# A change to a kernel

A Trainium2 kernel in Tile. Each change is traced through the code before it is run; then its result is given, and at the end why.

## The inputs

From the reference program:

~~~python
D_MODEL = 1024
BATCH = 1
SEQ = 1024
DEPTH = 1
SSM_GROUP = 16
SSM_GROUPS = D_MODEL // 32
SSM_WIDTH = SSM_GROUP * SSM_GROUPS
SSM_STATE = 64
DT_MIN = 1e-3
DT_MAX = 1e-1
FOX_HEAD_DIM = 64
FOX_HEADS = D_MODEL // 128
FOX_WIDTH = FOX_HEADS * FOX_HEAD_DIM
Q_BLOCK = 128
MEM_LEN = 256
MEM_HEADS = 4
MEM_HEAD_DIM = 128
MEM_WIDTH = MEM_HEADS * MEM_HEAD_DIM
FFN_HIDDEN = -(-8 * D_MODEL // (3 * 256)) * 256
N_BRANCHES = 2
RMS_EPS = 1e-6
SPLIT_Q = SSM_WIDTH
SPLIT_K = SPLIT_Q + FOX_WIDTH
SPLIT_V = SPLIT_K + FOX_WIDTH
SPLIT_F = SPLIT_V + FOX_WIDTH
SPLIT_G = SPLIT_F + FOX_HEADS
IN_WIDTH = SPLIT_G + N_BRANCHES * D_MODEL
kernel_name = "hybrid_s5_fox_gated_block"
~~~

The reference program's inputs, by name, type and shape:

~~~text
x: float32 [1, 1024, 1024]
mem: float32 [1, 256, 1024]
norm_mix: float32 [1, 1024]
w_in: float32 [1, 1024, 4104]
b_forget: float32 [1, 8]
lam_re: float32 [1, 32, 64]
lam_im: float32 [1, 32, 64]
log_dt: float32 [1, 32]
b_re: float32 [1, 32, 64, 16]
b_im: float32 [1, 32, 64, 16]
c_re: float32 [1, 32, 16, 64]
c_im: float32 [1, 32, 16, 64]
d_skip: float32 [1, 512]
w_glu: float32 [1, 512, 2048]
w_fox_o: float32 [1, 512, 1024]
w_mix_out: float32 [1, 1024, 1024]
norm_mem_q: float32 [1, 1024]
norm_mem_kv: float32 [1, 1024]
w_mem_q: float32 [1, 1024, 512]
w_mem_kv: float32 [1, 1024, 1024]
w_mem_o: float32 [1, 512, 1024]
norm_ffn: float32 [1, 1024]
w_ffn_in: float32 [1, 1024, 5632]
w_ffn_out: float32 [1, 2816, 1024]
norm_final: float32 [1024]
~~~

## The kernel

This version passes the check below. Parts that the changes do not touch are left out, as marked.

~~~python
from collections import namedtuple
from contextlib import ExitStack, contextmanager, nullcontext
import concourse.bass as bass
import concourse.tile as tile
from concourse import mybir
from concourse.masks import make_identity
from concourse._compat import with_exitstack
F32 = mybir.dt.float32
# ... lines 9 to 14 stand in the diff
PSUM = bass.MemoryType.PSUM
DRAM = bass.MemoryType.DRAM
P = 128
D = 1024
L = 1024
NT = 8
GRP = 32
NH = 8
DH = 64
ML = 256
MH = 4
FH = 2816
EPS = 1e-6
SLOT = 1040
RAW = 1072
# ... lines 30 to 35 stand in the diff
X60 Fn Fm G0 F1 D2 F0 G1 D3 F2 D0 Qn F3 An Qm Bn Cn Am Sn Bm Q1 Cm Tn1 Sm Tn0 En10 En00 en10 Tm1 W2 en00 Em10 w2
Tm0 Q0 em10 Em00 A0 B0 em00 C0 W3 K2 S1 Q2 w3 T10 D4 S0 k2 T11 F6 W0 K3 j2 E110 w0 E111 Q3 D1 e110 e111 D5 E100 A1
K0 F5 B1 E101 e100 k3 e101 C1 W4 S2 Q6 w4 T00 T21 k0 T01 E000 D7 S3 W1 V0 e000 E010 w1 E011 E001 W5 D6 e001 e010
K1 F4 E210 e011 D8 E211 w5 Q5 F7 D9 e210 W7 e211 j3 T20 j0 k1 w7 V1 E200 E201 W6 e200 e201 Db j1 Da w6 Q4 T31 T30
A2 E310 B2 V2 E311 e310 E300 e311 E301 C2 W8 S5 e300 V3 e301 Q7 S4 w8 T40 v0 T41 E400 y0 T51 E401 U00 W9 e400 e401
A3 B3 C3 E510 w9 E511 v1 E410 Wb e510 e511 y1 T50 Z2 S6 E411 U10 E500 Z0 E501 wb Wa L0 e500 e501 wa S7 T60 U30
E600 e410 E601 e411 e600 e601 u10 u00 T70 u30 T71 E700 T61 E701 e700 U20 E710 e701 E610 e710 E711 L1 E611 e711
# ... lines 43 to 57 left out
def f32(ap):
    return ap.bitcast(F32)
class Act:
    def __init__(self, pool, tag, bufs, nk, n, kg=2, name="a"):
        self.kg, self.width = kg, D // kg
        def mk(s):
            return [[pool.tile([P, D], F32R, tag=tag, bufs=bufs, name=f"{name}{s}{k}_{h}")
# ... lines 65 to 67 left out
    def rhs(self, k, h):
        return tuple(t[k // self.kg][h][:, k % self.kg, :] for t in (self.hi, self.lo))
    def tok(self, k, t, nk=1):
        h, o = divmod(t * P, self.width)
        i = k % self.kg
        return tuple(a[k // self.kg][h][:, i:i + nk, o:o + P] if nk > 1 else a[k // self.kg][h][:, i, o:o + P]
                     for a in (self.hi, self.lo))
def weave(main, side, lead=0):
    n, m, done = len(main) - lead, len(side), 0
    for i, f in enumerate(main):
        f()
        want = m if i + 1 == len(main) else max(0, (i + 1 - lead) * m // max(n, 1))
        while done < want:
            side[done]()
            done += 1
class Shared:
# ... lines 84 to 92 stand in the diff
        self.tc, self.nc = tc, tc.nc
        nc = self.nc
        self.V, self.A, self.G, self.T, self.S = nc.vector, nc.scalar, nc.gpsimd, nc.tensor, nc.sync
        self.const = ctx.enter_context(tc.tile_pool(name="const", bufs=1))
        self.small = ctx.enter_context(tc.tile_pool(name="small", bufs=3))
        self.wpool = ctx.enter_context(tc.tile_pool(name="wpool", bufs=4))
        self.dram = ctx.enter_context(tc.tile_pool(name="dram", bufs=1, space=DRAM))
        self.psum = ctx.enter_context(tc.tile_pool(name="psum", bufs=2, space=PSUM))
        self.ident = self.const.tile([P, P], F32, name="ident")
        make_identity(nc, self.ident)
        self.mhalf = self.const.tile([P, 2], F32, name="mhalf")
# ... lines 104 to 124 stand in the diff
        raw = self.wpool.tile([P, RAW], F32, tag="raw", bufs=2, name="raw")
        for off, shape, src in pieces:
            n = shape[0] * shape[1]
            self.S.dma_start(raw[:, off:off + n].rearrange("p (k c) -> p k c", k=shape[0]), src)
        hi = self.wpool.tile([P, WSLOT], F32R, tag="whi", name="whi")
        lo = self.wpool.tile([P, WSLOT], F32R, tag="wlo", name="wlo")
        with self.behind(behind):
            self.split(hi[:, :cols], lo[:, :cols], raw[:, :cols], pool_lo)
        return hi, lo
    def wblock(self, w, k0, nk, c0, nc_, pool_lo=False, behind=None):
        src = w[k0 * P:(k0 + nk) * P, c0:c0 + nc_].rearrange("(k p) c -> p k c", p=P)
        hi, lo = self.wload([(0, (nk, nc_), src)], nk * nc_, pool_lo, behind)
        return tuple(t[:, :nk * nc_].rearrange("p (k c) -> p k c", k=nk) for t in (hi, lo))
    def mm3(self, ps, lh, ll, rh, rl, first, last):
        T = self.T
        T.matmul(ps, lh, rh, start=first, stop=False)
        T.matmul(ps, lh, rl, start=False, stop=False)
        T.matmul(ps, ll, rh, start=False, stop=last)
    def gemm_t(self, ps, wh, wl, act, h, nk, k0=0):
        for k in range(nk):
            rh, rl = act.rhs(k, h)
            self.mm3(ps, wh[:, k0 + k, :], wl[:, k0 + k, :], rh, rl, k == 0, k == nk - 1)
    def split(self, hi, lo, src, pool_lo=False):
        self.A.copy(hi, src)
        (self.G if pool_lo else self.V).tensor_sub(lo, src, f32(hi))
    def rstd(self, src):
        ss = self.small.tile([P, 2], F32, name="ss")
        for i in range(2):
            self.A.activation(self.junk, src[:, 512 * i:512 * i + 512], AF.Square, scale=1.0 / 32, accum_out=ss[:, i:i + 1])
        return self.rsqrt(ss, parts=2)
    def rsqrt(self, ms, pool=True, parts=1):
        V, n = self.V, ms.shape[-1] // parts
        v, ri, t = [self.small.tile([P, n], dt, name=f"{s}{n}") for s, dt in (("ms", F32), ("r0", I32), ("rt", F32))]
        r = f32(ri)
        if parts == 2:
            V.tensor_scalar(out=v, in0=ms[:, 0:1], scalar1=ms[:, 1:2], scalar2=EPS, op0=ALU.add, op1=ALU.add)
        else:
            V.tensor_scalar(out=v, in0=ms, scalar1=EPS, scalar2=None, op0=ALU.add)
# ... lines 163 to 166 left out
        for _ in range(1 if pool else 3):
# ... lines 168 to 172 left out
        gb = pool.tile([P, D], F32, tag="gbc", bufs=1, name="gbc")
        self.S.dma_start(gb, g.partition_broadcast(P))
        return gb
    def norm_scale(self, xs, src, r, gb, pool=False):
        if pool:
            self.A.activation(xs, src, AF.Copy, scale=r)
            self.G.tensor_mul(xs, xs, gb)
        else:
            self.V.scalar_tensor_tensor(out=xs, in0=src, scalar=r, in1=gb, op0=ALU.mult, op1=ALU.mult)
    def turn(self, xs, b, bank):
        ps = self.bank(bank)
        for k in range(4):
            self.T.transpose(ps[:, k * P:(k + 1) * P], xs[:, (4 * b + k) * P:(4 * b + k + 1) * P], self.ident)
        return ps
# ... lines 187 to 194 left out
        ps = self.bank("misc")
        one = self.ident.bitcast(BF16)
        for _ in range(n):
            self.T.matmul(ps[:, :2 * P], one[:, :P], one, start=True, stop=True)
    def exp_parts(self, tile_, X):
        V = self.V
        xc, k, r, p = [tile_(s) for s in ("xc", "k", "r", "p")]
        V.tensor_scalar(out=xc, in0=X, scalar1=-87.0, scalar2=88.0, op0=ALU.max, op1=ALU.min)
        V.tensor_scalar(out=k, in0=xc, scalar1=INV_LN2, scalar2=MAGIC, op0=ALU.mult, op1=ALU.add)
        V.tensor_scalar(out=k, in0=k, scalar1=-MAGIC, scalar2=None, op0=ALU.add)
        V.scalar_tensor_tensor(out=r, in0=k, scalar=-LN2_HI, in1=xc, op0=ALU.mult, op1=ALU.add)
        V.scalar_tensor_tensor(out=r, in0=k, scalar=-LN2_LO, in1=r, op0=ALU.mult, op1=ALU.add)
        V.tensor_scalar(out=p, in0=r, scalar1=EXP_C[0], scalar2=None, op0=ALU.mult)
# ... lines 208 to 210 left out
        V.tensor_scalar(out=ib, in0=k, scalar1=127.0, scalar2=8388608.0, op0=ALU.add, op1=ALU.mult)
        return p, f32(ib)
    def sincos(self, pool, X, n, tag):
        V = self.V
# ... lines 215 to 218 left out
        k, h, h2, s, c = tl("k"), tl("h"), tl("h2"), tl("s"), tl("c")
        V.tensor_scalar(out=k, in0=X, scalar1=INV_2PI, scalar2=MAGIC, op0=ALU.mult, op1=ALU.add)
        V.tensor_scalar(out=k, in0=k, scalar1=-MAGIC, scalar2=None, op0=ALU.add)
        V.scalar_tensor_tensor(out=h, in0=k, scalar=-TWO_PI_1, in1=X, op0=ALU.mult, op1=ALU.add)
        V.scalar_tensor_tensor(out=h, in0=k, scalar=-TWO_PI_2, in1=h, op0=ALU.mult, op1=ALU.add)
        V.scalar_tensor_tensor(out=h, in0=k, scalar=-TWO_PI_3, in1=h, op0=ALU.mult, op1=ALU.add)
        V.tensor_scalar(out=h, in0=h, scalar1=0.5, scalar2=None, op0=ALU.mult)
        V.tensor_mul(h2, h, h)
        V.tensor_scalar(out=s, in0=h2, scalar1=SIN_C[0], scalar2=None, op0=ALU.mult)
        for a in SIN_C[1:]:
            V.scalar_tensor_tensor(out=s, in0=s, scalar=a, in1=h2, op0=ALU.add, op1=ALU.mult)
        V.scalar_tensor_tensor(out=s, in0=s, scalar=1.0, in1=h, op0=ALU.add, op1=ALU.mult)
        V.tensor_scalar(out=c, in0=h2, scalar1=COS_C[0], scalar2=None, op0=ALU.mult)
        for a in COS_C[1:]:
            V.scalar_tensor_tensor(out=c, in0=c, scalar=a, in1=h2, op0=ALU.add, op1=ALU.mult)
        sn, cs = tl("sn"), tl("cs")
        V.scalar_tensor_tensor(out=sn, in0=c, scalar=1.0, in1=s, op0=ALU.add, op1=ALU.mult)
        V.tensor_scalar(out=sn, in0=sn, scalar1=2.0, scalar2=None, op0=ALU.mult)
        V.tensor_mul(cs, s, s)
        V.tensor_scalar(out=cs, in0=cs, scalar1=-2.0, scalar2=1.0, op0=ALU.mult, op1=ALU.add)
        return sn, cs, s
@with_exitstack
def hybrid_block_kernel(ctx: ExitStack, tc: tile.TileContext, x, mem, norm_mix, w_in, b_forget,
# ... lines 242 to 244 left out
    B = Block(ctx, tc)
    nc, V, A, G, T, S = B.nc, B.V, B.A, B.G, B.T, B.S
    small, const, ident = B.small, B.const, B.ident
# ... lines 248 to 250 left out
    w_ffn_in, w_ffn_out = w_ffn_in[0], w_ffn_out[0]
# ... lines 252 to 260 left out
    with tc.tile_pool(name="ssm", bufs=1) as sp:
        s5 = S5(B, sp, lam_re[0], lam_im[0], log_dt[0], b_re[0], b_im[0], c_re[0], c_im[0], d_skip[0])
        with tc.tile_pool(name="xin", bufs=1) as xp:
            stage_in(B, xp, s5, x, mem, norm_mix[0], norm_mem_kv[0], w_in, w_mem_kv, uT, u_d, kv_d)
        with tc.tile_pool(name="qp", bufs=1, reuse_waits="tile") as qp:
# ... lines 266 to 268 left out
    sh = Shared(ctx.enter_context(tc.tile_pool(name="sh", bufs=1, reuse_waits="tile")))
    wg_d = B.dram.tile([4, P, 2 * D], F32, name="wg_d")
    glu = Glu(B, sh, yT, wg_d, gate_d)
    with tc.tile_pool(name="fox", bufs=1, reuse_waits="tile") as fp:
        Fox(B, fp, sh, uT, w_in, b_forget[0], cum_d, rd_d, att_d).run(y_d, yT, aT, w_glu, wg_d,
                                                                       [f for j in range(4) for f in glu.values(j)])
    with tc.tile_pool(name="st2", bufs=1, reuse_waits="tile") as s2:
        stage_tail(B, big, s2, sh, x, glu, aT, gate_d, kv_d, w_fox_o, w_mix_out, norm_mem_q[0], w_mem_q,
                   w_mem_o, norm_ffn[0], w_ffn_in, w_ffn_out, norm_final, out)
def stage_in(B, xp, s5, x, mem, g_mix, g_kv, w_in, w_mem_kv, uT, u_d, kv_d):
    V, A, T, S, small = B.V, B.A, B.T, B.S, B.small
    junk = xp.tile([P, D], BF16, name="junk")
    mT = Act(xp, "mT", 4, 8, ML, kg=4, name="m")
    tiles, gain, ss, rs, raw, w, ps, us, kv, hi = {}, {}, {}, {}, {}, {}, {}, [], [], {}
# ... lines 283 to 286 left out
        tiles[t] = xtile()
# ... lines 288 to 291 left out
    def square(t):
        i = t if t < 0 else t // 2
        if i not in ss:
            ss[i] = small.tile([P, 1 if t < 0 else 2], F32, name="ss1" if t < 0 else "ss2", bufs=2 if t < 0 else 4)
        c = 0 if t < 0 else t % 2
        A.activation(junk, tiles[t], AF.Square, scale=1.0 / 32, accum_out=ss[i][:, c:c + 1])
    def root_start(i):
        n = 1 if i < 0 else 2
        v, ri, t_ = [small.tile([P, n], dt, name=f"{s}{n}") for s, dt in (("ms", F32), ("r0", I32), ("rt", F32))]
        V.tensor_scalar(out=v, in0=ss[i], scalar1=EPS, scalar2=None, op0=ALU.add)
# ... lines 302 to 304 left out
        B.G.tensor_tensor(out=rs[i], in0=hi["root", i][0], in1=B.mhalf[:, 0:1 if i < 0 else 2], op=ALU.pow)
# ... lines 306 to 308 left out
        V.scalar_tensor_tensor(out=t_, in0=t_, scalar=-0.5, in1=v, op0=ALU.mult, op1=ALU.mult)
        V.scalar_tensor_tensor(out=rs[i], in0=t_, scalar=1.5, in1=rs[i], op0=ALU.add, op1=ALU.mult)
    def scale(t):
        r = rs[t] if t < 0 else rs[t // 2][:, t % 2:t % 2 + 1]
        B.norm_scale(tiles[t], tiles[t], r, gain[0 if t < 0 else 1])
    def turn(t, b):
        ps[t, b] = B.turn(tiles[t], b, ("misc", "pv")[b])
# ... lines 316 to 319 left out
    def evac_hi(t, b, i):
        src, h_, _ = part(t, b, i)
# ... lines 322 to 325 left out
    def wget(i):
# ... lines 327 to 334 left out
        elif i % 3 == 2:
            raw[i] = xp.tile([P, D], F32, tag="xraw", bufs=1, name="xraw")
        else:
            raw[i] = B.wpool.tile([P, RAW], F32, tag="raw", bufs=2, name="raw")[:, :D]
# ... lines 339 to 346 left out
    def whi(i):
        hi["w", i] = [B.wpool.tile([P, WSLOT], F32R, tag=t_, name=t_)[:, :D] for t_ in ("whi", "wlo")]
        h_, _, src = wparts(i)
# ... lines 350 to 357 left out
    def half(kind, i):
        if not kv:
            kv.extend(xp.tile([P, D], F32R, tag="kv", bufs=4, name="kv") for _ in range(4))
        n, o = (ML, 0) if kind == "k" else (512, 2)
        cs = slice(i * n, (i + 1) * n)
        return ps[kind, i][:, :n], kv[o][:, cs], kv[o + 1][:, cs]
    def half_hi(kind, i):
        src, h_, _ = half(kind, i)
# ... lines 366 to 393 left out
    acts = {"F": (fetch, tile_), "G": (gains, num), "Q": (square, tile_), "A": (root_start, name), "B": (root_guess, name),
            "C": (root_end, name), "S": (scale, tile_), "T": (turn, tile_), "E": (evac_hi, tile_), "e": (evac_lo, tile_),
            "D": (wget, hexa), "W": (whi, hexa), "w": (wlo, lambda a: (int(a[0], 16), a[1:] == "g")),
            "K": (keys, num), "k": (half_hi, lambda a: ("k", int(a))), "j": (half_lo, lambda a: ("k", int(a))),
            "V": (values, num), "v": (half_hi, lambda a: ("v", int(a))), "y": (half_lo, lambda a: ("v", int(a))),
            "Z": (kv_store, num), "U": (ssm_in, num), "u": (ssm_out, num), "L": (s5.load, num), "X": (B.warm, lambda a: (int(a),))}
    with B.in_order():
        for step in ORDER_IN.split():
# ... lines 402 to 404 left out
        for _ in s5.prepare():
            pass
def stage_ssm(B, s5, qp, uT, w_in, gate_d, u_d, y_d):
    A, S = B.A, B.S
# ... lines 409 to 415 left out
        ps = B.bank()
# ... lines 417 to 443 left out
def stage_tail(B, big, s2, sh, x, glu, aT, gate_d, kv_d, w_fox_o, w_mix_out, g_mq, w_mem_q, w_mem_o, g_ffn,
               w_ffn_in, w_ffn_out, g_fin, out):
    nc, V, A, G, T, S, small, ident = B.nc, B.V, B.A, B.G, B.T, B.S, B.small, B.ident
    NS2 = 16
    def bslot(dt=F32, name="b"):
        return big.tile([P, D], dt, tag="big", name=name)
    def slot(dt=F32, name="t"):
        return s2.tile([P, D], dt, tag="t", bufs=NS2, name=name)
    tmp = sh.tmp
# ... lines 453 to 458 left out
    def fox_part(j):
# ... lines 460 to 464 left out
        for h in range(2):
# ... lines 466 to 472 left out
            B.split(mh, ml, sg[:, cs])
# ... lines 474 to 482 left out
    H = [bslot(name=f"h{t}") for t in range(NT)]
    gq = B.bcast_gain(s2, g_mq)
    u2 = Act(s2, "t", NS2, 8, L, name="u2")
    def gemm_n(ps, act, t, w, nk):
        for k in range(nk):
            ah, al = act.tok(k, t)
            B.mm3(ps, ah, al, w[0][k], w[1][k], k == 0, k == nk - 1)
    def wslots(src, pool_lo):
        nk = src.shape[0] // P
        raw = B.wpool.tile([P, RAW], F32, tag="raw", bufs=2, name="raw")[:, :D]
        S.dma_start(raw.rearrange("p (k c) -> p k c", k=nk), src.rearrange("(k p) c -> p k c", p=P))
        hl = bslot(F32R, "wbh"), bslot(F32R, "wbl")
        B.split(*hl, raw, pool_lo)
        return [t_.rearrange("p (k c) -> p k c", k=nk) for t_ in hl]
    def mix_weights(c):
        wm = ([], [])
        for kk in range(4):
            if c == 0:
                hl = B.wblock(w_mix_out, 2 * kk, 2, 0, 512)
            else:
                hl = wslots(w_mix_out[2 * kk * P:(2 * kk + 2) * P, 512:D], False)
            for w_, t_ in zip(wm, hl):
                w_ += [t_[:, 0, :], t_[:, 1, :]]
        return wm
    def mix(t, c, wm):
        cs = slice(512 * c, 512 * c + 512)
        ps = B.bank()
# ... lines 510 to 516 stand in the diff
    w_d = B.dram.tile([AHEAD_IN, 7, P, D], F32, name="w_d")
    pre = {}
    def ahead(j):
        def keep(n, t_):
            A.dma_start(w_d[j, n], f32(t_))
        def pair(n):
            hl = tmp("wph", F32R), tmp("wpl", F32R)
            return hl, [[t_[:, o:o + 512] for t_ in hl] for o in (0, 512)]
        def fetch():
            pre[j] = [tmp("wpr") for _ in range(2)]
            for r_, c in zip(pre[j], (0, FH)):
                S.dma_start(r_.rearrange("p (k c) -> p k c", k=8),
                            w_ffn_in[:, c + j * P:c + (j + 1) * P].rearrange("(k p) c -> p k c", p=P))
        def plain():
            hl, _ = pair(0)
            B.split(*hl, pre[j][0])
            for i, t_ in enumerate(hl):
                keep(i, t_)
        def sums():
            ra, rb = pre[j]
            b22 = rb[:, 512:]
            hl, (w5, w6) = pair(2)
            V.tensor_add(ra[:, 512:], ra[:, 512:], b22)
            V.tensor_add(ra[:, :512], ra[:, :512], rb[:, :512])
            V.tensor_add(rb[:, :512], rb[:, :512], b22)
            B.split(*w5, ra[:, :512])
            V.tensor_add(ra[:, 512:], ra[:, 512:], ra[:, :512])
            V.tensor_add(ra[:, :512], ra[:, :512], b22)
            B.split(*w6, ra[:, :512])
            for i, t_ in enumerate(hl):
                keep(2 + i, t_)
        def seventh():
            e_ = tmp("wph", F32R)
            B.split(e_[:, :512], e_[:, 512:], pre[j][1][:, :512])
            keep(4, e_)
        def rest():
            ra, rb = pre.pop(j)
            hl, (w3, w4) = pair(5)
            B.split(*w3, rb[:, 512:])
# ... lines 556 to 562 left out
    weave(mixes, [f for j in range(AHEAD_IN) for f in ahead(j)], 4)
# ... lines 564 to 569 left out
        ps = B.bank()
        B.gemm_t(ps, *wq[h], u2, hf, 8)
        B.split(*qT.rhs(h, hf), ps)
    weave([lambda h=h: mem_q(h, 0) for h in range(MH)], [lambda t=t: norm(t, gq, u2) for t in range(4, 8)])
    kth, ktl, vh, vl = [slot(F32R, "kv") for _ in range(4)]
    gf = B.bcast_gain(s2, g_ffn)
    sc = float(DH * 2) ** -0.5
    pts, oT, pes = {}, {}, {}
    def mem_scores(hf, b, tt):
        t = 4 * hf + tt
        pe = sh.half("pe")
        mx = small.tile([P, 2], F32, name="mx")
        sm = small.tile([P, 2], F32, name="sm")
        ps = B.bank("mm")
        for i in range(2):
            h = 2 * b + i
            qh, ql = qT.tok(h, t)
            B.mm3(ps[:, i * ML:(i + 1) * ML], qh, ql, kth[:, h * ML:(h + 1) * ML], ktl[:, h * ML:(h + 1) * ML],
                  True, True)
        V.tensor_reduce(out=mx, in_=ps.rearrange("p (h k) -> p h k", h=2), axis=AX.X, op=ALU.max)
        V.tensor_scalar(out=mx, in0=mx, scalar1=-sc, scalar2=None, op0=ALU.mult)
        for i in range(2):
            A.activation(pe[:, i * ML:(i + 1) * ML], ps[:, i * ML:(i + 1) * ML], AF.Exp, bias=mx[:, i:i + 1],
                         scale=sc, accum_out=sm[:, i:i + 1])
        V.reciprocal(sm, sm)
        pev = pe.rearrange("p (h k) -> p h k", h=2)
        G.tensor_tensor(out=pev, in0=pev, in1=sm.unsqueeze(2).to_broadcast([P, 2, ML]), op=ALU.mult)
        pes[hf, b, tt] = pe
    def mem_turn(hf, b, tt):
        pe = pes.pop((hf, b, tt))
        if tt == 0:
            pts[b] = [(tmp("pth", F32R), tmp("ptl", F32R)) for _ in range(2)]
        pt = B.bank("misc")
        for i in range(4):
            T.transpose(pt[:, i * P:(i + 1) * P], pe[:, i * P:(i + 1) * P], ident)
        for i in range(2):
            hi, lo = [p_.rearrange("p (k c) -> p k c", k=2)[:, :, tt * P:(tt + 1) * P] for p_ in pts[b][i]]
            B.split(hi, lo, pt[:, 2 * i * P:2 * (i + 1) * P].rearrange("p (k c) -> p k c", k=2))
    def mem_values(hf, b):
        if b == 0:
            oT[hf] = [[(bslot if hf else slot)(F32R, n) for _ in range(2)] for n in ("oh", "ol")]
        oh, ol = oT[hf]
        for i in range(2):
            ps = B.bank("pv")
            for kt in range(2):
                cs = slice(kt * 512 + (2 * b + i) * P, kt * 512 + (2 * b + i + 1) * P)
# ... lines 616 to 631 stand in the diff
        for i in range(len(steps) + 1):
            if i < len(steps):
                fs.append(lambda s=steps[i]: mem_scores(hf, *s))
            if i > 0:
                fs.append(lambda s=steps[i - 1]: mem_turn(hf, *s))
                if steps[i - 1][1] == 3:
                    fs.append(lambda b=steps[i - 1][0]: mem_values(hf, b))
        return fs
    for i, s_ in enumerate((kth, ktl, vh, vl)):
        S.dma_start(f32(s_), kv_d[i])
    weave([lambda h=h: mem_q(h, 1) for h in range(MH)], cross(0))
    NF = FH // P
    h_d = B.dram.tile([NT, P, D], F32, name="h_d")
    x_d = B.dram.tile([4, P, D], F32, name="x_d")
    r_d = B.dram.tile([4, P, D], F32, name="r_d")
    comb = {}
    def blocks(name, mk):
        if name not in comb:
            comb[name] = [[mk(F32R, f"{name}{s}").rearrange("p (k c) -> p k c", k=2) for _ in range(2)] for s in "hl"]
        return comb[name]
    def put(name, mk, i, src, neg=False):
        hi_, lo_ = blocks(name, mk)
        for kk in range(2):
            sv = src[:, kk * 256:(kk + 1) * 256].rearrange("p (k c) -> p k c", k=2)
            hi, lo = [a[kk][:, :, i * P:(i + 1) * P] for a in (hi_, lo_)]
            if neg:
                A.activation(hi, sv, AF.Copy, scale=-1.0)
# ... lines 659 to 701 stand in the diff
            return slot(F32R, "wh0"), slot(F32R, "wl0")
        return [B.wpool.tile([P, WSLOT], F32R, tag=t_, name=t_)[:, :D] for t_ in ("whi", "wlo")]
    def w_kept(j, n, t_):
# ... lines 705 to 717 stand in the diff
        b_, e_ = wpair(j), slot(F32R, "we")
        if j < AHEAD_IN:
            for i, t_ in enumerate((*b_, e_)):
                w_kept(j, 2 + i, t_)
            wts[j, 5], wts[j, 6] = [[t_[:, o:o + 512] for t_ in b_] for o in (0, 512)]
            wts[j, 7] = e_[:, :512], e_[:, 512:]
            return
        ra, rb = raws[j]
        b22 = rb[:, 512:]
        V.tensor_add(ra[:, 512:], ra[:, 512:], b22)
        V.tensor_add(ra[:, :512], ra[:, :512], rb[:, :512])
        V.tensor_add(rb[:, :512], rb[:, :512], b22)
        wts[j, 5], wts[j, 6] = [[t_[:, o:o + 512] for t_ in b_] for o in (0, 512)]
        wts[j, 7] = e_[:, :512], e_[:, 512:]
        B.split(*wts[j, 5], ra[:, :512])
        V.tensor_add(ra[:, 512:], ra[:, 512:], ra[:, :512])
        V.tensor_add(ra[:, :512], ra[:, :512], b22)
        B.split(*wts[j, 6], ra[:, :512])
        B.split(*wts[j, 7], rb[:, :512])
    def w_last(j):
        d_ = slot(F32R, "wdh"), slot(F32R, "wdl")
        wts[j, 3], wts[j, 4] = [[t_[:, o:o + 512] for t_ in d_] for o in (0, 512)]
        if j < AHEAD_IN:
            for i, t_ in enumerate(d_):
                w_kept(j, 5 + i, t_)
            return
        ra, rb = raws.pop(j)
        B.split(*wts[j, 3], rb[:, 512:])
        B.split(*wts[j, 4], ra[:, 512:])
    def prod(j, n, ps, first):
        wh, wl = [t_.rearrange("p (k c) -> p k c", k=4) for t_ in wts.pop((j, n))]
        hi, lo = comb[(None, "A11", "A12", "S4", "A22", "S1", "S2", "S3")[n]]
        for k in range(4):
            rh, rl = hi[k // 2][:, k % 2, :], lo[k // 2][:, k % 2, :]
# ... lines 752 to 765 stand in the diff
        prod(j, 6, b1, False)
        a1 = ev[j, "a1"] = sh.half("a1")
        A.copy(a1, b1)
# ... lines 769 to 775 stand in the diff
        g = gs[j] = tmp("g")
        prod(j, 3, b1, False)
        V.scalar_tensor_tensor(out=g[:, :512], in0=b1, scalar=-1.0, in1=a0, op0=ALU.mult, op1=ALU.mult)
        prod(j, 4, b3, False)
        add = V.tensor_add(a1, a1, b3)
        A.activation(a1, a1, AF.Silu)
        G.tensor_mul(g[:, 512:], a1, c1)
        if j > 0:
            with B.tc.issue_after(add.ins):
                out_sums((j - 1) // 2, (j - 1) % 2)
# ... lines 786 to 789 left out
    def gated(p):
        ge, go = gs.pop(2 * p), gs.pop(2 * p + 1)
        a11, a21, a12, a22 = ge[:, :512], ge[:, 512:], go[:, :512], go[:, 512:]
        s24, s3 = slot(name="s24"), sh.half("s3")
        for n, a_ in ((1, a11), (2, a12), (4, a22)):
            S.dma_start(c_d[n, p], a_)
        V.tensor_sub(s3, a11, a21)
        V.tensor_sub(a21, a22, a21)
        V.scalar_tensor_tensor(out=s24[:, :512], in0=a21, scalar=-1.0, in1=a11, op0=ALU.mult, op1=ALU.subtract)
        V.scalar_tensor_tensor(out=s24[:, 512:], in0=s24[:, :512], scalar=-1.0, in1=a12, op0=ALU.mult,
                               op1=ALU.subtract)
# ... lines 801 to 809 stand in the diff
        w1, w2 = wout[p]
        b11, b12, b21, b22 = w1[:, :512], w1[:, 512:], w2[:, :512], w2[:, 512:]
        for n, o, i in ((5, b11, b12), (7, b12, b22), (6, b22, b11), (4, b21, b22))[2 * part:2 * part + 2]:
            V.tensor_add(o, o, i)
# ... lines 814 to 842 stand in the diff
            w_first(j + 1)
            w_sums(j + 1)
        f = w_fetch(j + 2) if j + 2 < NF else f
        if j % 2:
            out_fetch(j // 2, f.ins)
        else:
            gated(j // 2 - 1)
    LAST, AHEAD = 3, 7
    ORDER = (1, 2, 6, 7, 5, 4, 3)
    seq = [(n, p) for n in ORDER for p in range(NP)]
    ops, Hf = {}, {}
    ssq = small.tile([P, 2 * NT], F32, name="ssq", bufs=1)
    def o_get(m):
        n, p = seq[m]
        r_ = slot(name="or")
        S.dma_start(r_[:, :512], c_d[n, p])
        if n < 4:
            j, c = 2 * p + (n > 1), 512 * (n > 2)
            src = w_ffn_out[j * P:(j + 1) * P, c:c + 512]
        else:
# ... lines 863 to 869 stand in the diff
        hi, lo = ops[m]
        ps = sets[n in (2, 7, 4)][i]
        gi = slice(i * P, (i + 1) * P)
        for k, (l_, r_) in enumerate(((hi, hi), (hi, lo), (lo, hi))):
            T.matmul(ps, l_[:, gi], r_[:, 512:], start=n < 3 and p == 0 and k == 0 or n == 7 and p == 0 and k == 0,
                     stop=p == NP - 1 and k == 2, skip_group_check=True)
    def o_add(n, i):
        t, c, op = {1: (0, 0, ALU.add), 2: (0, 0, ALU.add), 6: (4, 0, ALU.add), 7: (4, 1, ALU.subtract),
                    5: (4, 1, ALU.subtract), 4: (4, 0, ALU.add), 3: (0, 1, ALU.subtract)}[n]
        h = Hf[t + i][:, 512 * c:512 * c + 512]
        V.tensor_tensor(out=h, in0=h, in1=sets[n in (2, 7, 4)][i], op=op)
    def square(t, c):
        A.activation(B.junk, Hf[t][:, 512 * c:512 * c + 512], AF.Square, scale=1.0 / 32,
# ... lines 883 to 889 stand in the diff
            S.dma_start(out[t * P:(t + 1) * P, cs], Hf[t][:, cs])
    for m in range(4):
        o_get(m)
    end(NF - 1)
    for m in range(4, AHEAD):
# ... lines 895 to 897 left out
    gfin = B.bcast_gain(s2, g_fin)
    sets = [[B.bank(t_) for t_ in tags] for tags in (("sc", "sc", "misc", "mm"), ("mm", "mm", "pv", "pv"))]
    for m, (n, p) in enumerate(seq):
# ... lines 901 to 904 left out
        if m + AHEAD < len(seq):
            o_get(m + AHEAD)
        if n < 3 and p in (2, 4, 6, 8):
            t = 4 * (n - 1) + p // 2 - 1
            Hf[t] = slot(name="hf")
            S.dma_start(Hf[t], h_d[t])
        if p == NP - 1:
            for i in range(4):
# ... lines 913 to 918 stand in the diff
    for i in range(4):
        for m in range(len(seq) - LAST, len(seq)):
            o_mm(m, i)
        o_add(3, i)
        square(i, 1)
        finish(i)
class Glu:
    def __init__(self, B, sh, yT, w_glu, gate_d):
        self.B, self.sh, self.yT, self.w_glu, self.gate_d = B, sh, yT, w_glu, gate_d
# ... lines 928 to 932 left out
    def product(self, j, h, b):
        ps = self.B.bank("mm" if b == 0 else None)
        self.B.gemm_t(ps, *self.w[j], self.yT, h, 4, k0=4 * b)
        if j not in self.out:
            self.out[j] = self.sh.tmp("sg")
# ... lines 938 to 940 left out
        ps, dst = self.product(j, h, 0)
        self.B.V.tensor_copy(dst, ps)
    def sigmoid(self, j, h):
        ps, dst = self.product(j, h, 1)
        sb = self.sh.half("sb").rearrange("p (t c) -> p t c", t=4)
        self.B.A.activation(sb, ps, AF.Sigmoid)
        self.B.V.tensor_mul(dst, dst, sb)
    def gate(self, j):
        for h in range(2):
            cs = slice(512 * h, 512 * h + 512)
            ga = self.sh.half("ga")
# ... lines 952 to 959 left out
class S5:
    def __init__(self, B, sp, lam_re, lam_im, log_dt, b_re, b_im, c_re, c_im, d_skip):
        self.B, self.sp = B, sp
        self.raw = (lam_re, lam_im, log_dt, b_re, b_im, c_re, c_im, d_skip)
    def load(self, part):
        B, sp = self.B, self.sp
        lam_re, lam_im, log_dt, b_re, b_im, c_re, c_im, d_skip = self.raw
        V, T, S, ident = B.V, B.T, B.S, B.ident
# ... lines 968 to 991 left out
        ps = B.bank("misc")
# ... lines 993 to 1001 left out
    def prepare(self):
        B, sp, cT, bb, dbc, par = self.B, self.sp, self.cT, self.braw, self.dbc, self.par
        V, A, G = B.V, B.A, B.G
# ... lines 1005 to 1007 left out
        p_, s_ = B.exp_parts(lambda s: pt(f"edt_{s}", [16]), ld)
        dt = pt("dt", [16])
        V.scalar_tensor_tensor(out=dt, in0=p_, scalar=1.0, in1=s_, op0=ALU.add, op1=ALU.mult)
# ... lines 1011 to 1014 left out
        mult = [1, 2, 3, 4, 5, 6, 7, 8, 16, 32, 64, 128, 256, 512]
# ... lines 1016 to 1020 left out
        p_, s_ = B.exp_parts(lambda s: sp.tile([P, 14 * 16], F32, tag=f"trg_{share[s]}", bufs=1, name=f"ela_{s}")[:, :128],
                             ka.rearrange("p k j -> p (k j)"))
        R = pt("R", [8, 16])
        Rf = R.rearrange("p k j -> p (k j)")
        V.scalar_tensor_tensor(out=Rf, in0=p_, scalar=1.0, in1=s_, op0=ALU.add, op1=ALU.mult)
        em = pt("em", [16])
        V.scalar_tensor_tensor(out=em, in0=s_[:, 0:16], scalar=-1.0, in1=s_[:, 0:16], op0=ALU.add, op1=ALU.bypass)
# ... lines 1028 to 1031 left out
        sn, cs, sh = B.sincos(sp, mt.rearrange("p k j -> p (k j)"), 14 * 16, "trg")
        yield
        self.sn = sn.rearrange("p (k j) -> p k j", k=14)
        self.cs = cs.rearrange("p (k j) -> p k j", k=14)
# ... lines 1036 to 1040 left out
        for t_, s2 in zip(self.ld, self.la):
# ... lines 1042 to 1047 left out
        V.scalar_tensor_tensor(out=xr, in0=t1, scalar=-2.0, in1=xr, op0=ALU.mult, op1=ALU.add)
# ... lines 1049 to 1062 left out
        self.bb = [pt("bb_re", [16, 16]), pt("bb_im", [16, 16])]
        tb = sp.tile([P, 256], F32, tag="craw", bufs=2, name="tb").rearrange("p (j n) -> p j n", j=16)
        bc = lambda q_: q_.unsqueeze(2).to_broadcast([P, 16, 16])
        V.tensor_tensor(out=self.bb[0], in0=bb[0], in1=bc(qr), op=ALU.mult)
        V.tensor_tensor(out=tb, in0=bb[1], in1=bc(qi), op=ALU.mult)
        V.tensor_sub(self.bb[0], self.bb[0], tb)
        V.tensor_tensor(out=self.bb[1], in0=bb[1], in1=bc(qr), op=ALU.mult)
# ... lines 1070 to 1085 left out
    def t2(self, name, bufs=1):
        return self.qp.tile([P, 512], F32, tag=f"q_{name}", bufs=bufs, name=name)
    def slot(self, name, bufs=1):
        return self.qp.tile([P, D], F32, tag=name, bufs=bufs, name=name)
    def weights(self, q):
        B, t2 = self.B, self.t2
        V, A, G = B.V, B.A, B.G
# ... lines 1093 to 1124 left out
        for k in range(7):
            n = 1 << k
            E = V if k > 4 else G
# ... lines 1128 to 1141 left out
    def turn_weights(self, q):
        B = self.B
        V, A, G, T, S = B.V, B.A, B.G, B.T, B.S
# ... lines 1145 to 1164 left out
    def states(self, q, u_d):
        B, t2 = self.B, self.t2
        V, A, G, T, S = B.V, B.A, B.G, B.T, B.S
# ... lines 1168 to 1225 left out
class Fox:
# ... lines 1227 to 1241 left out
    def values_of_v(self, b, t):
        B = self.B
        V, A = B.V, B.A
# ... lines 1245 to 1256 left out
    def log_forget(self):
# ... lines 1258 to 1261 left out
        tmp = [t_[:, 64 * i:64 * i + 64] for t_ in both for i in range(8)]
        xl, ax, ee, s_, s2 = tmp[:5]
# ... lines 1264 to 1267 left out
        pp, sc = B.exp_parts(lambda s: tmp[5 + "xc k r p ib".split().index(s)], ax)
# ... lines 1269 to 1280 left out
    def cumulate(self):
        B, fp, xl = self.B, self.fp, self.logf
        V, A, G, T, S = B.V, B.A, B.G, B.T, B.S
# ... lines 1284 to 1317 left out
    def project(self, h):
        B = self.B
        V, A, S = B.V, B.A, B.S
        K1, K2, Q1, Q2 = self.hb[h % 2]
        def load(behind=None):
            src = lambda c: self.w_in[:, c + h * DH:c + (h + 1) * DH].rearrange("(k p) c -> p k c", p=P)
            raw = self.raw[h] = B.wpool.tile([P, RAW], F32, tag="raw", bufs=2, name="raw")[:, :D]
# ... lines 1325 to 1384 left out
    def scores(self, h, qc, kt):
        B, fp = self.B, self.fp
        V, A, G, T = B.V, B.A, B.G, B.T
# ... lines 1388 to 1418 left out
    def values_lo(self):
        h, qc, kt, off, ph, pl = self.lo_todo.pop(0)
        ps = self.pvs[h, qc]
        last = kt == 4 * qc + 3
# ... lines 1423 to 1427 left out
    def finish(self, h):
# ... lines 1429 to 1434 left out
        rb = self.fp.tile([64, L], F32, tag="rb", bufs=2, name="rb")
        self.spread = S.dma_start(rb, self.rd_d[h].partition_broadcast(64))
        self.rb[h] = rb
    def divide(self, h):
        B, S = self.B, self.B.S
        num, rb = self.num.pop(h), self.rb.pop(h)
# ... lines 1441 to 1567 left out
~~~

## The check

Each version is built for the chip and then run in the instruction-level simulator with its race detector on. The run must end, and the outputs must be finite and agree with the reference within bounds. A version can fail by a data race, a semaphore race, a deadlock, NaN or inf, wrong values, a read of memory that it has not written, or a refusal by the build. The simulator fills memory that was never written with NaN and refuses most reads of bytes that still belong to an earlier tile. Tile gives a tile its slot at its first write; tiles of one tag take their slots in the order in which the code first writes them, while other ready work may be reordered; a deadlock over slots is found when the kernel is built.

## Change 1, to the kernel above

~~~diff
--- before.py
+++ after.py
@@ -9,6 +9,7 @@
 F32R = mybir.dt.float32r
 I32 = mybir.dt.int32
 BF16 = mybir.dt.bfloat16
+POOL = mybir.EngineType.Pool
 AF = mybir.ActivationFunctionType
 ALU = mybir.AluOpType
 AX = mybir.AxisListType
@@ -30,6 +31,11 @@
 WSLOT = 1088
 NEG = -1.0e30
 PSLOT = (0, 0, 1, 2, 3, 3, 4, 5, 5, 6, 7, 8, 9, 10, 10, 11)
+ORDER_FFN = """
+W0 W1 q20 q21 r2 c2 x4 h2 m40 q40 q30 q31 r3 F20 m41 q41 t2 r4 c3 p2 h3 m50 q50 t3 c4 h4 p3 x5 m51 q51 r5 t4 f4 c5
+h5 m60 q60 g4 S24 S34 S14 R4 m61 q61 r6 t5 f5 c6 x6 h6 m70 q70 g5 S25 m71 q71 r7 S35 S15 R5 U0 c7 h7 x7 a00 t6 f6
+W2 a01 U1 t7 g6 f7 R6 a10 S26 g7 S27 R7 S36 a11 S37 S16 S17 F21 L0 a20 a21 M0 N0 N1 N2 N3 L1 U2 M1 F301 O E0 E1
+"""
 RSLOT = (1, 2, 2, 3, 4, 4, 5, 6, 7, 7, 8, 8)
 RSLOT_LATE = (0, 1, 2, 3, 4, 4, 5, 5, 6, 6, 7, 7)
 ORDER_IN = """
@@ -84,9 +90,9 @@
     def __init__(self, pool):
         self.pool = pool
     def tmp(self, name, dt=F32):
-        return self.pool.tile([P, D], dt, tag="tmp", bufs=4, name=name)
+        return self.pool.tile([P, D], dt, tag="tmp", bufs=5, name=name)
     def half(self, name, dt=F32):
-        return self.pool.tile([P, 512], dt, tag="half", bufs=5, name=name)
+        return self.pool.tile([P, 512], dt, tag="half", bufs=8, name=name)
 class Block:
     BANKS = {"mm": 3, "sc": 2, "pv": 2, "misc": 1}
     def __init__(self, ctx, tc):
@@ -104,21 +110,27 @@
         nc.vector.memset(self.mhalf, -0.5)
         self.junk = self.const.tile([P, 512], BF16, name="junk")
         self.nbank = 0
+        self.chain = {}
     def bank(self, tag=None):
         if tag is None:
             self.nbank = (self.nbank + 1) % 5
             tag = ("mm", "sc", "mm", "sc", "mm")[self.nbank]
         return self.psum.tile([P, 512], F32, tag=tag, bufs=self.BANKS[tag], name=tag)
     @contextmanager
-    def in_order(self):
-        traced = self.nc.cur_bb.bb.instructions
-        n, last = len(traced), {}
+    def in_order(self, but=()):
+        bb = self.nc.cur_bb
+        traced = bb.bb.instructions
+        prev = traced[-1]
         yield
+        assert self.nc.cur_bb is bb
+        n = next(k for k in reversed(range(len(traced))) if traced[k] is prev) + 1
         for i in traced[n:]:
-            if i.engine in last:
-                self.tc.add_manual_dep(i, last[i.engine], mybir.DependencyInfo(
+            if i.engine in but:
+                continue
+            if i.engine in self.chain:
+                self.tc.add_manual_dep(i, self.chain[i.engine], mybir.DependencyInfo(
                     mybir.DependencyClass.NoSync, mybir.DependencyReason.DATA), reason="in_order")
-            last[i.engine] = i.name
+            self.chain[i.engine] = i.name
     def behind(self, ins):
         return nullcontext() if ins is None else self.tc.issue_after(ins.ins)
     def wload(self, pieces, cols, pool_lo=False, behind=None):
@@ -510,7 +522,7 @@
         gemm_n(ps, mT, t, wm, 8)
         V.tensor_add(H[t][:, cs], ps, load(x[t * P:(t + 1) * P, cs], "xr"))
     def norm(t, gb, act):
-        xs = s2.tile([P, D], F32, tag="xs", bufs=1, name="xs")
+        xs = s2.tile([P, D], F32, tag="xs", bufs=2, name="xs")
         B.norm_scale(xs, H[t], B.rstd(H[t]), gb)
         B.norm_turn(xs, act, t)
     AHEAD_IN = 2
@@ -616,16 +628,18 @@
                 ks = slice(512 * kt, 512 * kt + 512)
                 B.mm3(ps, vh[:, cs], vl[:, cs], pts[b][i][0][:, ks], pts[b][i][1][:, ks], kt == 0, kt == 1)
             B.split(oh[b][:, i * 512:(i + 1) * 512], ol[b][:, i * 512:(i + 1) * 512], ps)
+    def mem_half(t, c):
+        oh, ol = oT[t // 4]
+        cs = slice(512 * c, 512 * c + 512)
+        ps = B.bank()
+        for h in range(MH):
+            o = (h % 2) * 512 + (t % 4) * P
+            B.mm3(ps, oh[h // 2][:, o:o + P], ol[h // 2][:, o:o + P], wo[h][0][:, 0, cs], wo[h][1][:, 0, cs],
+                  h == 0, h == MH - 1)
+        V.tensor_add(H[t][:, cs], H[t][:, cs], ps)
     def mem_out(t):
-        oh, ol = oT[t // 4]
         for c in range(2):
-            cs = slice(512 * c, 512 * c + 512)
-            ps = B.bank()
-            for h in range(MH):
-                o = (h % 2) * 512 + (t % 4) * P
-                B.mm3(ps, oh[h // 2][:, o:o + P], ol[h // 2][:, o:o + P], wo[h][0][:, 0, cs], wo[h][1][:, 0, cs],
-                      h == 0, h == MH - 1)
-            V.tensor_add(H[t][:, cs], H[t][:, cs], ps)
+            mem_half(t, c)
     def cross(hf):
         steps = [(b, tt) for b in range(2) for tt in range(4)]
         fs = []
@@ -659,43 +673,75 @@
                 V.scalar_tensor_tensor(out=lo, in0=sv, scalar=-1.0, in1=f32(hi), op0=ALU.mult, op1=ALU.subtract)
             else:
                 B.split(hi, lo, sv)
+    nrm = {}
+    def nsquare(t, c):
+        if c == 0:
+            nrm["ss", t] = small.tile([P, 2], F32, name="nss", bufs=4)
+        A.activation(B.junk, H[t][:, 512 * c:512 * c + 512], AF.Square, scale=1.0 / 32,
+                     accum_out=nrm["ss", t][:, c:c + 1])
+    def nroot(t):
+        v, ri, rt_ = [small.tile([P, 1], dt, name=f"n{s_}") for s_, dt in (("ms", F32), ("r0", I32), ("rt", F32))]
+        ss = nrm.pop(("ss", t))
+        V.tensor_scalar(out=v, in0=ss[:, 0:1], scalar1=ss[:, 1:2], scalar2=EPS, op0=ALU.add, op1=ALU.add)
+        G.tensor_tensor(out=f32(ri), in0=v, in1=B.mhalf[:, 0:1], op=ALU.pow)
+        nrm["r", t] = v, f32(ri), rt_
+    def nscale(t):
+        v, r, rt_ = nrm.pop(("r", t))
+        V.tensor_mul(rt_, r, r)
+        V.scalar_tensor_tensor(out=rt_, in0=rt_, scalar=-0.5, in1=v, op0=ALU.mult, op1=ALU.mult)
+        V.scalar_tensor_tensor(out=r, in0=rt_, scalar=1.5, in1=r, op0=ALU.add, op1=ALU.mult)
+        xs = nrm["xs", t] = s2.tile([P, D], F32, tag="xs", bufs=2, name="xs")
+        B.norm_scale(xs, H[t], r, gf)
+    def nturn(t):
+        xs = nrm.pop(("xs", t))
+        nrm["ps", t] = [B.turn(xs, b, ("misc", "pv")[b]) for b in range(2)]
+    def hstore(t):
+        S.dma_start(h_d[t], H[t])
+    def nput(t):
+        ps = nrm.pop(("ps", t))
+        for b in range(2):
+            xf = sh.half("xf")
+            A.copy(xf, ps[b])
+            S.dma_start(x_d[t][:, 512 * b:512 * b + 512], xf)
+            put(("A11", "A12")[b], slot, t, xf)
+    def xload(t):
+        nrm["xa", t] = tmp("xa")
+        S.dma_start(nrm["xa", t], x_d[t - 4])
+    def nfirst(t):
+        ps, xa = nrm.pop(("ps", t)), nrm["xa", t]
+        sx, s3 = nrm["s", t] = tmp("sx"), sh.half("s3")
+        A.copy(sx[:, 512:], ps[1])
+        V.tensor_sub(s3, xa[:, :512], ps[0])
+        V.tensor_sub(sx[:, :512], ps[0], sx[:, 512:])
+    def nsecond(t):
+        xa, (sx, _) = nrm["xa", t], nrm["s", t]
+        V.tensor_sub(xa[:, :512], sx[:, :512], xa[:, :512])
+        V.scalar_tensor_tensor(out=xa[:, 512:], in0=xa[:, :512], scalar=-1.0, in1=xa[:, 512:], op0=ALU.mult,
+                               op1=ALU.subtract)
+    def rstore(t):
+        S.dma_start(r_d[t - 4][:, :512], nrm["xa", t][:, 512:])
+        S.dma_start(r_d[t - 4][:, 512:], nrm["s", t][0][:, 512:])
+    def nput_s(n, t):
+        xa, (sx, s3) = nrm["xa", t], nrm["s", t]
+        put(n, *((slot, t - 4, xa[:, :512]) if n == "S2" else (bslot, t - 4, s3) if n == "S3" else
+                 (bslot, t - 4, sx[:, :512])), neg=n == "S1")
     def norm_blocks(t):
-        i = t % 4
-        xs = s2.tile([P, D], F32, tag="xs", bufs=1, name="xs")
-        B.norm_scale(xs, H[t], B.rstd(H[t]), gf)
-        S.dma_start(h_d[t], H[t])
-        ps = [B.turn(xs, b, ("misc", "pv")[b]) for b in range(2)]
-        if t < 4:
-            for b in range(2):
-                xf = sh.half("xf")
-                A.copy(xf, ps[b])
-                S.dma_start(x_d[i][:, 512 * b:512 * b + 512], xf)
-                put(("A11", "A12")[b], slot, i, xf)
-            return
-        xa, sx, s3 = tmp("xa"), tmp("sx"), sh.half("s3")
-        S.dma_start(xa, x_d[i])
-        a11, a12, s1n, a22 = xa[:, :512], xa[:, 512:], sx[:, :512], sx[:, 512:]
-        A.copy(a22, ps[1])
-        V.tensor_sub(s3, a11, ps[0])
-        V.tensor_sub(s1n, ps[0], a22)
-        V.tensor_sub(a11, s1n, a11)
-        V.scalar_tensor_tensor(out=a12, in0=a11, scalar=-1.0, in1=a12, op0=ALU.mult, op1=ALU.subtract)
-        put("S2", slot, i, a11)
-        put("S3", bslot, i, s3)
-        put("S1", bslot, i, s1n, neg=True)
-        S.dma_start(r_d[i][:, :512], a12)
-        S.dma_start(r_d[i][:, 512:], a22)
+        for c in range(2):
+            nsquare(t, c)
+        for f in (nroot, nscale, hstore, nturn, nput):
+            f(t)
     def norm_rest(i):
         y = tmp("xr")
         S.dma_start(y, r_d[i])
         put("S4", bslot, i, y[:, :512])
         put("A22", bslot, i, y[:, 512:])
-    raws, wts, ev = {}, {}, {}
-    def w_fetch(j):
-        raws[j] = B.wpool.tile([P, RAW], F32, tag="raw", bufs=2, name="raw")[:, :D], tmp("rawb")
-        for r_, c in zip(raws[j], (0, FH)):
+    raws, wts, ev, marks = {}, {}, {}, {}
+    def w_fetch(j, parts=(0, 1)):
+        for i in parts:
+            r_ = B.wpool.tile([P, RAW], F32, tag="raw", bufs=2, name="raw")[:, :D] if i == 0 else tmp("rawb")
+            raws[j] = (r_,) if i == 0 else (raws[j][0], r_)
             f = S.dma_start(r_.rearrange("p (k c) -> p k c", k=8),
-                            w_ffn_in[:, c + j * P:c + (j + 1) * P].rearrange("(k p) c -> p k c", p=P))
+                            w_ffn_in[:, i * FH + j * P:i * FH + (j + 1) * P].rearrange("(k p) c -> p k c", p=P))
         return f
     def wpair(j):
         if j < 0:
@@ -705,13 +751,13 @@
         S.dma_start(f32(t_), w_d[j, n])
     def w_first(j):
         if j < AHEAD_IN:
-            a_ = wpair(j - 1 if j == 0 else j)
+            a_ = wpair(-1)
             for i, t_ in enumerate(a_):
                 w_kept(j, i, t_)
             wts[j, 1], wts[j, 2] = [[t_[:, o:o + 512] for t_ in a_] for o in (0, 512)]
             return
-        ra, rb = raws[j]
-        a_ = wpair(j - 1 if j == 0 else j)
+        ra = raws[j][0]
+        a_ = wpair(j)
         B.split(*a_, ra)
         wts[j, 1], wts[j, 2] = [[t_[:, o:o + 512] for t_ in a_] for o in (0, 512)]
     def w_sums(j):
@@ -752,14 +798,19 @@
             for i, (l_, r_) in enumerate(((wh, rh), (wh, rl), (wl, rh))):
                 T.matmul(ps, l_[:, k, :], r_, start=first and k == 0 and i == 0, stop=k == 3 and i == 2,
                          skip_group_check=True)
-    def start(j):
-        b1, b2 = ev[j, "b1"], _ = B.bank("mm"), B.bank("sc")
+    def start_first(j):
+        b1 = ev[j, "b1"] = B.bank("mm")
         prod(j, 1, b1, True)
         a0 = ev[j, "a0"] = sh.half("a0")
         A.copy(a0, b1)
+    def start_second(j):
+        a0, b2 = ev[j, "a0"], B.bank("sc")
         prod(j, 2, b2, True)
         V.tensor_add(a0, a0, b2)
         A.activation(a0, a0, AF.Silu)
+    def start(j):
+        start_first(j)
+        start_second(j)
     def middle(j):
         b1 = ev[j, "b1"]
         b3 = ev[j, "b3"] = B.bank("pv")
@@ -769,7 +820,7 @@
         prod(j, 7, b3, True)
         prod(j, 5, b1, False)
         c1 = ev[j, "c1"] = sh.half("c1")
-        A.copy(c1, b1)
+        marks["c1"] = A.copy(c1, b1)
         V.scalar_tensor_tensor(out=c1, in0=c1, scalar=-1.0, in1=b3, op0=ALU.mult, op1=ALU.subtract)
     def end(j):
         b1, b3, a0, a1, c1 = [ev.pop((j, s_)) for s_ in ("b1", "b3", "a0", "a1", "c1")]
@@ -801,9 +852,9 @@
         for n, a_ in ((7, s3), (5, a21), (6, s24[:, :512]), (3, s24[:, 512:])):
             S.dma_start(c_d[n, p], a_)
     wout = {}
-    def out_fetch(p, ins):
-        wout[p] = s2.tile([P, D], F32, tag="gbc", bufs=1, name="wo1"), s2.tile([P, D], F32, tag="xs", bufs=1, name="wo2")
-        with B.tc.issue_after(ins):
+    def out_fetch(p, ins=None):
+        wout[p] = s2.tile([P, D], F32, tag="gbc", bufs=1, name="wo1"), s2.tile([P, D], F32, tag="xs", bufs=2, name="wo2")
+        with nullcontext() if ins is None else B.tc.issue_after(ins):
             for i in range(2):
                 S.dma_start(wout[p][i], w_ffn_out[(2 * p + i) * P:(2 * p + i + 1) * P, :])
     def out_sums(p, part):
@@ -814,29 +865,22 @@
             S.dma_start(t_d[n, p], o)
     wo = [B.wblock(w_mem_o, k, 1, 0, D) for k in range(MH)]
     weave([lambda t=t: mem_out(t) for t in range(4)], cross(1) + [lambda t=t: norm_blocks(t) for t in range(2)])
-    w_first(0)
-    weave([lambda t=t: mem_out(t) for t in range(4, 8)], [lambda t=t: norm_blocks(t) for t in range(2, 6)])
-    w_sums(0)
-    start(0)
-    norm_blocks(6)
-    w_first(1)
-    norm_blocks(7)
-    start(1)
-    w_fetch(2)
-    w_last(0)
-    w_sums(1)
-    for i in range(4):
-        norm_rest(i)
-    middle(0)
-    end(0)
-    w_last(1)
-    w_first(2)
-    middle(1)
-    w_sums(2)
-    out_fetch(0, w_fetch(3).ins)
+    steps = {"m": lambda a: mem_half(int(a[0]), int(a[1])), "q": lambda a: nsquare(int(a[0]), int(a[1])),
+             "r": lambda a: nroot(int(a)), "c": lambda a: nscale(int(a)), "t": lambda a: nturn(int(a)),
+             "h": lambda a: hstore(int(a)), "p": lambda a: nput(int(a)), "x": lambda a: xload(int(a)),
+             "f": lambda a: nfirst(int(a)), "g": lambda a: nsecond(int(a)), "R": lambda a: rstore(int(a)),
+             "S": lambda a: nput_s("S" + a[0], int(a[1])), "N": lambda a: norm_rest(int(a)),
+             "W": lambda a: w_first(int(a)), "U": lambda a: w_sums(int(a)), "L": lambda a: w_last(int(a)),
+             "F": lambda a: w_fetch(int(a[0]), tuple(map(int, a[1:]))),
+             "a": lambda a: (start_first, start_second)[int(a[1])](int(a[0])), "M": lambda a: middle(int(a)),
+             "E": lambda a: end(int(a)), "O": lambda a: out_fetch(0)}
+    with B.in_order((POOL,)):
+        for step in ORDER_FFN.split():
+            steps[step[0]](step[1:])
     for j in range(2, NF):
-        start(j)
-        end(j - 1)
+        if j > 2:
+            start(j)
+            end(j - 1)
         w_last(j)
         middle(j)
         if j + 1 < NF:
@@ -863,7 +907,8 @@
             src = t_d[n, p]
         S.dma_start(r_[:, 512:], src)
         hl = wpair(0) if m < 4 else (bslot(F32R, "oh"), bslot(F32R, "ol"))
-        B.split(*hl, r_)
+        with B.behind(marks["c1"] if 3 < m < AHEAD else None):
+            B.split(*hl, r_)
         ops[m] = hl
     def o_mm(m, i):
         n, p = seq[m]
@@ -883,7 +928,10 @@
                      accum_out=ssq[:, 2 * t + c:2 * t + c + 1])
     def finish(t):
         r = B.rsqrt(ssq[:, 2 * t:2 * t + 2], parts=2)
-        for c in range(2):
+        if t < 4:
+            A.activation(Hf[t][:, :512], Hf[t][:, :512], AF.Copy, scale=r)
+            A.dma_start(out[t * P:(t + 1) * P, :512], Hf[t][:, :512])
+        for c in range(1 if t < 4 else 0, 2):
             cs = slice(512 * c, 512 * c + 512)
             V.scalar_tensor_tensor(out=Hf[t][:, cs], in0=Hf[t][:, cs], scalar=r, in1=gfin[:, cs], op0=ALU.mult,
                                    op1=ALU.mult)
@@ -913,6 +961,8 @@
                 o_add(n, i)
                 if n in (2, 5):
                     square(i if n == 2 else 4 + i, n // 3)
+                    if n == 2:
+                        G.tensor_mul(Hf[i][:, :512], Hf[i][:, :512], gfin[:, :512])
                 if n == 4:
                     square(4 + i, 0)
                     finish(4 + i)
~~~

### Trace

**Step 1. The hunks in order.**
- Adds `POOL` and `ORDER_FFN`.
- `Shared`: `tmp` 4 to 5 bufs, `half` 5 to 8.
- `in_order` gets a chain that lives in `self.chain`, skips the engines in `but`, and finds its start by `traced[k] is prev`.
- Tag `xs` goes from 1 to 2 bufs.
- `mem_out` becomes two `mem_half` calls.
- `norm_blocks` is cut into `nsquare`, `nroot`, `nscale`, `nturn`, `hstore`, `nput`, `xload`, `nfirst`, `nsecond`, `rstore`, `nput_s`.
- `w_fetch` can fetch one part.
- `w_first(1)` now takes `wpair(-1)`, tag `t`, instead of `whi`/`wlo`.
- `start` is split in two; `marks["c1"]` is kept; `out_fetch` may have no `ins`.
- The hand-written opening of the FFN becomes `ORDER_FFN` under `in_order((POOL,))`; the loop skips `start`/`end` at j = 2.
- `o_get` may be held behind `c1`.
- `finish` for t < 4 scales on ScalarE and stores from `A`; `G.tensor_mul` by `gfin` comes earlier.

**Step 2. Names and data in the order string.** Is anything read before it is written?
- `x4`, `x5` read `x_d[0]`, `x_d[1]`, stored by `norm_blocks(0)` and `norm_blocks(1)`. `x6`, `x7` come after `p2`, `p3`.
- Each `r` follows both `q` of its row: `m61 q61 r6`, `m71 q71 r7`.
- `F20` sets `raws[2]` with one entry, and `W2` reads only `raws[j][0]`. `F21` adds the second entry before `U2`.
- `N0` to `N3` read `r_d` after `R4` to `R7`.
- `O` fills `wout[0]` before `E1` calls `out_sums(0, 0)`.

No gap is found here.

**Step 3. The split norm arithmetic.** `nfirst` forms s3 = a11 - ps0 and s1n = ps0 - a22. `nsecond` forms a11 = s1n - a11 and a12 = -a11 - a12. `rstore` keeps a12 and a22, and `nput_s` puts a11, s3 and the negated s1n. These are the removed lines regrouped, with the same operands. `G.tensor_tensor` with `ALU.pow` has SBUF operands only, so GpSimd stays off PSUM.

**Step 4. PSUM banks.** `a00`, `a10`, `a20` each hold a `b1` from `mm`: three live, with `BANKS["mm"]` = 3. No other `mm` request follows before `E0`. `M0` and `M1` hold two `pv` banks, and `middle(2)` needs one only after `E0`. `misc` goes t2, p2, t3, p3, t4, f4, t5, f5, t6, f6, t7, f7, never two turns without a read between. The banks suffice.

**Step 5. `tmp` and `half`.** `tmp` in write order as far as `N3`: xa4, xa5, sx4, sx5, xa6, xa7, sx6, sx7, rawb2, xr0 to xr3. xa7 needs a slot freed by `R4`, which is earlier on the sync queue. At `F21` the live tiles are xa6, sx6, xa7, sx7 and rawb2: five of five. `half` at its fullest holds a0 three times, a1 twice, c1 twice: seven of eight. Both hold. The SBUF growth is 4 KiB for `tmp`, 6 KiB for `half`, 4 KiB for `xs`; the total cannot be formed from the printed lines.

**Step 6. Tag `t`, 16 slots (`NS2 = 16`).** How many rotate during the FFN opening? `blocks` makes two hi and two lo tiles per name. `A11`, `A12` and `S2` use `slot`, so they hold 12 tiles, read by `prod` in every j up to 21. Four slots rotate. The kv slots and `oT[0]` are released after the preceding weave's work.
- `W0` takes wh0, wl0 and `W1` takes another pair: 4 of 4.
- `U0` needs `slot(F32R, "we")`. All four are taken, so its `w_kept` load waits on the sync queue for `a00` and `a01`, the readers of W0's pair.

Is that already a cycle? On TensorE, `a00`, `t6`, `a01` lie ahead. They read `A11`, `A12`, W0's weights and xs6, with `c6` done earlier. `h7` and `x7` wait behind the load, but `a01` reads neither. So `a01` runs, two slots free, we0 gets one and `U1`'s we1 the other. This place resolves.

**Step 7. `L0` to `E1`, same four slots.** `a10`, `a11` free W1's pair, and `L0` takes it as wdh, wdl. Live: we0, we1, wd0h, wd0l. The string continues `a20 a21 M0 N0 N1 N2 N3 L1 U2 M1 F301 O E0 E1`.
- `M0` runs `prod(0, 7, ...)`, the last reader of we0: one slot free.
- `L1` wants two: wd1h takes the free one. wd1l waits for `prod(1, 7, ...)` in `M1`, or for `E0`, which runs `prod(0, 3)` and `prod(0, 4)`.
- `U2` has j = 2, not below `AHEAD_IN = 2`, and takes one more `slot(F32R, "we")`. Its first write is ScalarE's copy in `B.split(*wts[j, 7], rb[:, :512])`. This tile comes after wd1h and wd1l in the tag's order.
- Once `prod(1, 7)` frees we1, that slot goes to wd1l. we2 then needs a wd0 slot, which only `E0` releases.

**Step 8. Can TensorE reach `E0`?** In `M1` the order is `prod(j, 6, b1, False)`, `A.copy(a1, b1)`, `prod(j, 7, b3, True)`, `prod(j, 5, b1, False)`. The last writes `b1`, which the copy must first read, so TensorE waits for ScalarE. `in_order((POOL,))` chains every ScalarE instruction, and `U2`'s copies precede `M1`'s. So:
- ScalarE: `A.copy(a1, b1)` of `M1` sits behind `U2`'s write of we2.
- we2 waits for wd0h or wd0l.
- Those wait for `E0`'s matmuls on TensorE.
- `E0` sits behind `prod(1, 5, b1)`, which waits for the ScalarE copy.

The cycle closes. Might another order break it? `POOL` alone is exempt, and none of these instructions is on it. If we2 could take we0's slot ahead of wd1, all would go through, but tiles of one tag are first written in code order, and `L1` stands before `U2`.

**Step 9. Was this slack present before?** The old order was `w_last(0)`, `w_sums(1)`, `middle(0)`, `end(0)`, `w_last(1)`, `w_first(2)`, `middle(1)`, `w_sums(2)`. `end(0)` freed wd0 before wd1 was asked for, and `middle(1)` freed we1 before we2. Four slots sufficed. The new order asks for wd1 and we2 before `E0`: wd0 2 + we1 1 + wd1 2 + we2 1 = 6 against 4, or 5 even after we1 is gone.

**Step 10. Remaining places.** `whi` in write order is U0, W2, U1, U2 after the four `wo` tiles: four of four, free after `m71`. `finish(t)` for t < 4 uses column half 0 already multiplied by `gfin` on GpSimd, after `square(i, 0)` is traced, so its sum takes the unscaled values. The `o_add(n, i)` for half 0 of t < 4 are those of n = 1 and 2, both done. The late `B.behind(marks["c1"])` points backward. None of these fails sooner.

**Step 11. Weighing.** The slot cycle of steps 7 and 8 depends on no timing: it follows from 12 held tiles, 4 rotating ones, the ScalarE chain and the `b1` write after read. It would be met while the kernel is built, before any value is computed. The forecast is a deadlock over tag `t`, between `U2`'s "we" tile and `E0`. The remaining doubt is the slot order between wd1 and we2.

Verdict before the run: it deadlocks (chance of passing: 6 in 100).

### Result

The version deadlocked.

~~~text
DeadlockException: Deadlock detected!
Tile mm_9407 (needed by I-9408, InstMatmult from kernel.py::799) is waiting for a slot of tag 'mm' (without tag= or offset=, a tile's tag is its name) of pool 'psum' (bufs=3); all of that tag's slots are held by mm_8936, mm_9010, mm_9074.
Tile we_9200 (needed by I-9210, InstTensorCopy from kernel.py::160) is waiting for a slot of tag 't' of pool 'st2' (bufs=16); all of that tag's slots are held by A11h_8537, A11h_8538, A11l_8539, A11l_8540, A12h_8548, A12h_8549, A12l_8550, A12l_8551, S2h_8801, S2h_8802, S2l_8803, S2l_8804, wdh_9070, wdh_9194, wdl_9071, wdl_9195.
Tile raw_9390 (needed by I-9391, InstDMACopy from kernel.py::743) is waiting for a slot of tag 'raw' (without tag= or offset=, a tile's tag is its name) of pool 'wpool' (bufs=2); all of that tag's slots are held by raw_8642, raw_9254.
If the tiles on a line above must be live at the same time, raise bufs= for their tag or give some of them another tag.
  line 1613, in kernel: with _tile.TileContext(nc) as tc:
~~~

## Why change 1 failed

Another version passed the same check. Against the failing version:

~~~diff
--- before.py
+++ after.py
@@ -34,7 +34,7 @@
 ORDER_FFN = """
 W0 W1 q20 q21 r2 c2 x4 h2 m40 q40 q30 q31 r3 F20 m41 q41 t2 r4 c3 p2 h3 m50 q50 t3 c4 h4 p3 x5 m51 q51 r5 t4 f4 c5
 h5 m60 q60 g4 S24 S34 S14 R4 m61 q61 r6 t5 f5 c6 x6 h6 m70 q70 g5 S25 m71 q71 r7 S35 S15 R5 U0 c7 h7 x7 a00 t6 f6
-W2 a01 U1 t7 g6 f7 R6 a10 S26 g7 S27 R7 S36 a11 S37 S16 S17 F21 L0 a20 a21 M0 N0 N1 N2 N3 L1 U2 M1 F301 O E0 E1
+W2 a01 U1 t7 g6 f7 R6 a10 S26 g7 S27 R7 S36 a11 S37 S16 S17 L0 N0 N1 N2 N3 F21 a20 a21 M0 L1 M1 U2 F301 O E0 E1
 """
 RSLOT = (1, 2, 2, 3, 4, 4, 5, 6, 7, 7, 8, 8)
 RSLOT_LATE = (0, 1, 2, 3, 4, 4, 5, 5, 6, 6, 7, 7)
~~~

The 16 slots of tag `t` (`NS2 = 16`) ran out. The message lists four tiles each of `A11`, `A12` and `S2` (12), plus `wdh_9070`, `wdl_9071` from `L0` and `wdh_9194`, `wdl_9195` from `L1`. The waiting tile `we_9200` is `slot(F32R, "we")` of `w_sums(2)`. Its first write, I-9210, is the `A.copy` in `split`.

The failing order ends `L1 U2 M1 F301 O E0 E1`. `L1` took the slots that `prod(0, 7)` and `prod(1, 7)` freed. The next slots come only from `prod(0, 3)` and `prod(0, 4)` in `E0`. TensorE cannot reach `E0`, because `prod(j, 5, b1, False)` of `M1` accumulates into the bank that `A.copy(a1, b1)` must read first. `in_order((POOL,))` chains that copy behind `U2`'s stalled one on ScalarE. The `mm_9407` and `raw_9390` lines are likely consequences further on.

The decisive rules are the `in_order` chain, from the code, and first writes per tag in code order, from the check's text.

The repair writes `L1 M1 U2`. The `a1` copy then precedes the wait, TensorE passes `M1` and runs `E0`, and we2 gets a wd0 slot. That cures the cycle. The earlier `L0` and `N0` to `N3`, and the later `F21`, are not what breaks it (not run alone).

On a chip. The build stops while the instructions are being ordered, so no program exists and nothing reaches a chip.

The trace in hindsight. The forecast was right, by the real cause. Steps 7 and 8 decided it: 12 held tiles plus four wd tiles make 16, and `A.copy(a1, b1)` of `M1` stands behind `U2`'s write of we2. Recounted, step 9's 6 against 4, or 5 once we1 is gone, holds, as do step 5's seven `half` tiles and five `tmp` tiles. The result settles step 11's doubt: both tiles of wd1 hold slots while we2 waits. No deciding step rested on left-out lines; only step 5's SBUF total stayed open, and the passing version, with the same buffer counts, settles that it fits.

To carry over. When steps of a hand-written order are moved under a per-engine chain, count the rotating slots of each shared tag at every first write, and check that the instruction freeing the next slot does not need, through a PSUM bank, a later instruction of the engine that waits.
